# A change to a kernel

A Trainium2 kernel in raw Bass. Each change is traced through the code before it is run; then its result is given, and at the end why.

## The inputs

From the reference program:

~~~python
D_MODEL = 2048
BATCH = 1
SEQ = 256
DEPTH = 2
CTX_LEN = 256
GRID_W = 64
D_MIX = D_MODEL
D_CONV = D_MIX // 2
D_RET = D_MIX - D_CONV
RET_HEADS = 8
RET_HEAD_DIM = D_RET // RET_HEADS
CONV_WIDTH = 3
CHUNK = 128
D_IN = 4 * D_CONV + 4 * D_RET
ROPE_BASE = 10000.0
RET_DECAY_OFFSET = 5.0
EPS = 1e-6
DEPTH_2 = 1
HEAD_DIM = 128
MIX_WIDTH = D_MODEL
N_HEADS_TOTAL = MIX_WIDTH // HEAD_DIM
N_HEADS_SB = N_HEADS_TOTAL // 2
N_HEADS_DIL = N_HEADS_TOTAL - N_HEADS_SB
SB_WIDTH = N_HEADS_SB * HEAD_DIM
DIL_WIDTH = N_HEADS_DIL * HEAD_DIM
IN_WIDTH = 3 * (SB_WIDTH + DIL_WIDTH)
IN_SPLITS = (SB_WIDTH, 2 * SB_WIDTH, 3 * SB_WIDTH, 3 * SB_WIDTH + DIL_WIDTH, 3 * SB_WIDTH + 2 * DIL_WIDTH)
D_FF = -(-8 * D_MODEL // (3 * 256)) * 256
PLI_DIM = 256
BLOCK = 128
DIL_GROUPS = ((128, 1), (512, 4), (2048, 16))
NUM_BUCKETS = 32
MAX_DISTANCE = 2048
RMS_EPS = 1e-6
_first_inputs = second_inputs
_narrow_inputs = second_inputs
_drawn_inputs = setup_inputs
def setup_inputs(seed=0):
    out = dict(first_inputs(seed))
    for name, value in second_inputs(seed + 1).items():
        if name != "x":
            out[name + "_2"] = value
    return out
def setup_inputs(seed=0):
    import zlib
    import numpy as np
    out = dict(_drawn_inputs(seed))
    spreads = {}
    factors = {}
    for name, (base, spread) in spreads.items():
        noise = np.random.default_rng([zlib.crc32(name.encode()), seed]).standard_normal(out[name].shape)
        drawn = base * np.exp(spread * noise) if base else spread * noise
        out[name] = jnp.asarray(drawn.astype(out[name].dtype))
    for name, factor in factors.items():
        out[name] = (out[name] * factor).astype(out[name].dtype)
    return out
~~~

## The kernel

This version passes the check below. Parts that the changes do not touch are left out, as marked.

~~~python
import numpy as np
import concourse.bass as bass
import concourse.mybir as mybir
from contextlib import ExitStack, contextmanager
P = 128
D = 2048
KT = D // P
TOK = 256
HALF = 1024
HEADS = 8
FF = 5632
FKT = FF // P
EPS = 1e-6
SLOTS = 4
LEAD = 3
SIDE_SLOTS = 2
SIDE_CHUNKS = 16
PHASES = [
    ("mod0", 8, 8, 1024), ("in0_conv", 7, 8, 1024), ("in0_ret", 8, 8, 1024),
    ("out0", 4, 8, 1024), ("in1_conv", 8, 8, 1024),
    ("in1_ret", 8, 8, 1024), ("out1", 4, 8, 1024), ("sb", 8, 8, 768), ("dil", 8, 8, 768),
    ("out2", 4, 8, 1024), ("ffn_up", 22, 8, 1024), ("ffn_down", 4, 22, 1024),
    ("proj", 1, 4, 1024), ("gate", 4, 8, 1024),
]
BASE, SHAPE = {}, {}
_n = 0
for _name, _c, _per, _w in PHASES:
    BASE[_name], SHAPE[_name] = _n, (_c, _per, _w)
    _n += _c * _per
PIECES = _n
LAST = 64
SQUARE_AT = {1: [0], 2: [1, 2], 3: [3, 4], 4: [5], 5: [6], 6: [7]}
SUM_AT = {4: [0], 5: [1], 6: [2, 3], 7: [4, 5], 8: [6, 7]}
COPY_AT = {8 * i + 8: i for i in range(8)}
TURN_AT = {8 * i + 10: i for i in range(7)}
TURNED_AT = {8 * i + 11: i for i in range(7)}
AFFINE_AT = {28: [(0, 0)], 29: [(0, 1)], 44: [(1, 0)], 45: [(1, 1)], 60: [(2, 0)], 61: [(2, 1)]}
AFFINE_AT = {q - 8: v for q, v in AFFINE_AT.items()}
HIGH_AT = {q + 1: v for q, v in AFFINE_AT.items()}
LOW_AT = {q + 2: v for q, v in AFFINE_AT.items()}
X_AT = {12: 0, 13: 1, 14: 2, 15: 3, 16: 4, 18: 5, 25: 6, 27: 7, 29: 8, 31: 9, 43: 10, 45: 11, 47: 12, 56: 13, 58: 14, 60: 15}
A_AFTER = {20: 0, 28: 1, 36: 2, 44: 3, 52: 4, 60: 5}
BANK_AFTER = {24 + 8 * j + 2 * t: (j, t) for j in range(5) for t in range(4)}
LINKS = {'pool_ret': 1, 'act_in0_conv': 7, 'act_in0_ret': 7, 'act_out0': 4, 'act_in1_conv': 0, 'act_in1_ret': 0, 'act_sb': 8, 'act_dil': 8, 'act_ffn_up': 0, 'act_gate': 0, 'dve_mod0': 0, 'dve_in0_conv': 11, 'dve_in0_ret': 14, 'dve_out0': 0, 'dve_mod1': 0, 'dve_in1_conv': 6, 'dve_in1_ret': 6, 'dve_sb': 8, 'dve_dil': 10, 'dve_ffn_up': 0, 'dve_gate': 2, 'pe_mod0': 0, 'pe_in0_conv': 0, 'pe_in0_ret': 0, 'pe_out0': 0, 'pe_mod1': 0, 'pe_in1_conv': 0, 'pe_in1_ret': 0, 'pe_sb': 0, 'pe_dil': 0, 'pe_ffn_up': 0, 'pe_gate': 0}
# ... lines 45 to 51 stand in the diff
MATS = ["ident", "ones"]
ATTN_MATS = ["later"]
WIDE = ["cos", "sin", "dpos", "dneg", "dscale", "dctxf", "dctxb"]
def shape_constants():
    i = np.arange(P)
    mats = {
        "ident": np.eye(P), "later": i[:, None] > i[None, :], "ones": np.ones((P, P)),
    }
    f = 32
    inv = (np.float32(10000.0) ** (-np.arange(f, dtype=np.float32) / np.float32(f))).astype(np.float32)
    pos = np.arange(TOK)
    ang = np.stack([(pos // 64), (pos % 64)], 1).astype(np.float32)[:, :, None] * inv
    cos = np.cos(ang.astype(np.float32)).astype(np.float32)
    sin = np.sin(ang.astype(np.float32)).astype(np.float32)
    cos = np.stack([cos, cos], 2).reshape(TOK, 128)
    sin = np.stack([-sin, sin], 2).reshape(TOK, 128)
    rows = lambda a: np.concatenate([a, a], 1).reshape(2, P, 256).transpose(1, 0, 2).reshape(P, 512)
    key = (np.arange(2)[None, :, None] * P + i[:, None, None])
    q = np.arange(TOK)[None, None, :]
    d = q - key
    wide = {
        "cos": rows(cos), "sin": rows(sin), "dpos": np.maximum(d, 0), "dneg": np.maximum(-d, 0),
        "dscale": (1 + (d == 0)) * np.float32(P ** -0.5), "dctxf": q + TOK - key, "dctxb": TOK - q + key,
    }
    earlier = (key < q).astype(np.float32).reshape(P, 512)
    earlier = np.concatenate([earlier[:, 0:256], earlier[:, 384:512]], 1)
    n = np.arange(384)
    dist = 255 - n
    dd = np.maximum(dist, 0)
    big = 16 + (np.log(np.maximum(dd, 1).astype(np.float32) / np.float32(16)) / np.float32(np.log(128.0))
                * np.float32(16)).astype(np.int32)
    bucket = np.where(dd < 16, dd, np.minimum(big, 31))
    onehot = (np.arange(32)[:, None] == bucket[None, :]) & (dist >= 0)[None, :]
    times = (dist <= 128).astype(int) + (dist % 4 == 0) + (dist % 16 == 0)
    times = np.where(dist >= 0, times, 0)
    add = np.where(times > 0, np.log(np.maximum(times, 1)), -1e30)
    f32 = lambda a: np.ascontiguousarray(a, np.float32)
    return (f32(np.concatenate([mats[m] for m in MATS], 1)),
            f32(np.concatenate([wide[m].reshape(P, 512) for m in WIDE], 1)),
            f32(np.concatenate([-earlier, earlier] + [mats[m] for m in ATTN_MATS], 1)),
# ... lines 92 to 95 left out
    def link(self, ins):
        self.n += 1
        ins.then_inc(self.sem, 1)
        self.eng.wait_ge(self.sem, self.at + self.total + self.n)
# ... lines 100 to 109 left out
        body(1, 1)
        pairs = (chunks - 2) // 2
        with eng.Fori(0, pairs) as i, chain.turn(key, i, pairs):
            body(2 * i + 2, 0)
            body(2 * i + 3, 1)
        return
    if not paired:
        looped = 4 if key.endswith("_ret") else chunks - 1
        with eng.Fori(0, looped) as i, chain.turn(key, i, looped):
            body(i + 1, 1)
        for c in range(looped + 1, chunks):
            body(c, 1)
        return
    pairs = (chunks - 2) // 2
    if pairs > 1:
        with eng.Fori(0, pairs) as i, chain.turn(key, i, pairs):
            body(2 * i + 1, 1)
            body(2 * i + 2, 0)
    else:
        body(1, 1)
        body(2, 0)
    body(chunks - 1, 1)
def build(nc, a, out):
    F32, F32R = mybir.dt.float32, mybir.dt.float32r
    ALU, ACT, AX = mybir.AluOpType, mybir.ActivationFunctionType, mybir.AxisListType
    ds = bass.ds
    top = ExitStack()
    sb = lambda scope, n, shape, dt=F32: scope.enter_context(nc.sbuf_tensor(n, shape, dt))
    scratch = nc.dram_tensor("bias_by_distance", [HEADS, 8, 384], F32, kind="Internal").ap()
    gate_rows = nc.dram_tensor("gate_rows", [3, KT, P], F32, kind="Internal").ap()
    with top:
        X = sb(top, "X", [P, 4 * D])
        raw = sb(top, "raw", [P, SLOTS, 1024])
        w_hi = sb(top, "w_hi", [P, SLOTS, 1024], F32R)
        w_lo = sb(top, "w_lo", [P, SLOTS, 1024], F32R)
        mats = sb(top, "mats", [P, len(MATS) * P])
        cols = sb(top, "cols", [P, NCOLS])
        ssq = sb(top, "ssq", [P, 4, 4])
        rstd = sb(top, "rstd", [P, 4])
        rstd_root = sb(top, "rstd_root", [P, 4])
# ... lines 150 to 158 stand in the diff
        a_raw = sb(first, "a_raw", [P, 2, 1024])
        a_hi = sb(first, "a_hi", [P, 2, 1024], F32R)
        a_lo = sb(first, "a_lo", [P, 2, 1024], F32R)
        first.close()
        gates = sb(layer, "gates", [P, 2, D])
        wide = sb(layer, "wide", [P, len(WIDE) * 512])
        lg = sb(layer, "lg", [P, 32])
        cvec = sb(layer, "cvec", [P, 2 * KT + P])
        c_parts = sb(layer, "c_parts", [P, 4 * KT + P], F32R)
        modT = sb(layer, "modT", [P, 2, 32])
        side_raw = gates[:, 0, :].rearrange("p (s n) -> p s n", s=SIDE_SLOTS)
        side_acc = gates[:, 1, 0:1024].rearrange("p (v n) -> p v n", v=2)
        side_junk = gates[:, 1, 1024:1024 + P]
        side_cols = sb(layer, "side_cols", [P, 2, 4])
        sideT = sb(layer, "sideT", [P, 2, 64])
        mod_a = sb(layer, "mod_a", [P, 2, KT])
        u = sb(layer, "u", [P, 4, 512])
        qk = sb(layer, "qk", [P, 2, 256])
        qT = sb(layer, "qT", [P, 512])
        kT = sb(layer, "kT", [P, 512])
        scores = sb(layer, "scores", [P, 2560])
        sT = scores[:, 0:1024].rearrange("p (b q) -> p b q", b=4)
        zr = scores[:, 1024:1536].rearrange("p (t n) -> p t n", t=4)
        decay = scores[:, 1536:2560].rearrange("p (b q) -> p b q", b=4)
        rot = sT[:, 2:4, :]
        sTc = qk
        g = scores[:, 0:1024][:, 0:516].rearrange("p (b n) -> p b n", b=2)
        dtmp = sb(layer, "dtmp", [P, 512])
        acc = decay[:, 0:2, :].rearrange("p b q -> p (b q)")
        stats = sb(layer, "stats", [P, 4, 6])
        mv = sb(layer, "mv", [P, 4, 2])
        root = sb(layer, "root", [P, 4])
        msb = sb(layer, "msb", [P, 512])
# ... lines 192 to 197 stand in the diff
        u2s = sb(attn, "u2", [P, 2, 2, 384])
        on = sb(attn, "on", [P, 2, 128])
        hjunk = sb(attn, "hjunk", [P, P])
        rsums = sb(attn, "rsum", [P, 2, 2])
        hsq = sb(attn, "hsq", [P, 2])
        hroot = sb(attn, "hroot", [P, 2])
        hr = sb(attn, "hr", [P, 2])
        rmax = sb(attn, "rmax", [P, 2])
        spare = sb(attn, "spare", [P, 116])
        mixrow = sb(attn, "mixrow", [P, D])
        maskd = sb(attn, "maskd", [P, 2 * 384 + len(ATTN_MATS) * P])
        onehot = sb(attn, "onehot", [32, 384])
        relb = sb(attn, "relb", [32, HEADS])
        dadd = sb(attn, "dadd", [HEADS, 384])
        ext = sb(attn, "ext", [HEADS, 384])
        qkT = sb(attn, "qkT", [P, 512])
        t1 = sb(attn, "t1", [P, 384])
        t2 = sb(attn, "t2", [P, 384])
        t3 = sb(attn, "t3", [P, 384])
        t4 = sb(attn, "t4", [P, 384])
        aT = sb(attn, "aT", [P, 384])
        attn.close()
        block2 = ExitStack()
        h_hi = sb(block2, "h_hi", [P, KT * 256], F32R)
        h_lo = sb(block2, "h_lo", [P, KT * 256], F32R)
        xs2 = sb(block2, "xs2", [P, 2, 512])
        inv_row = sb(block2, "inv_row", [P, 256])
        ffn = ExitStack()
        f_hi = sb(ffn, "f_hi", [P, FKT * 256], F32R)
        f_lo = sb(ffn, "f_lo", [P, FKT * 256], F32R)
        ffn.close()
        pli = ExitStack()
        sig = sb(pli, "sig", [P, 2, 512])
        ptok = sb(pli, "ptok", [P, 2 * 256])
        p_hi = sb(pli, "p_hi", [P, 2 * 256], F32R)
        p_lo = sb(pli, "p_lo", [P, 2 * 256], F32R)
        pp = sb(pli, "pp", [P, 2, D])
        pli.close()
        block2.close()
        late = ExitStack()
        frow = sb(late, "frow", [P, D])
        late.close()
        fs, ff = xs2[:, 0, :], xs2[:, 1, :]
        diag = [fs[:, 0:P], fs[:, P:2 * P]]
        main = [top.enter_context(nc.psum_tensor(f"main{i}", [P, 512], F32)) for i in range(4)]
        aux = [top.enter_context(nc.psum_tensor(f"aux{i}", [P, 512], F32)) for i in range(4)]
        S = {}
        def sem(name):
            if name not in S:
                S[name] = top.enter_context(nc.semaphore(name))
            return S[name]
        raw_in = [sem(f"raw_in{i}") for i in range(SLOTS)]
        side_in = [sem(f"side_in{i}") for i in range(SIDE_SLOTS)]
        hi_split, lo_split = sem("hi_split"), sem("lo_split")
        eaten = sem("eaten")
# ... lines 253 to 259 stand in the diff
                  "rt_qa rt_kd rt_s rt_sT rt_o rt_v rt_sq rt_n rt_yT rt_y out_x x_in gate_row x_grp pre_sq mask_in "
                  "bT bT2 bT3 bT4 bT5 mix_in fr_in pt_in p_ready px_h pj_done bank_done a_T a_qk a_z s_l s_lk s_lat s_s s_e a_aT a_o "
                  "a_sq a_n a_yT a_y d_L d_p d_pT d_r f_g f_s f_p inv_d inv_T inv_in f_hi f_lo bank0_done fin_sq fin_x gt_x stored out_sq").split():
            sem(n)
        s = S
        mat = lambda n: mats[:, MATS.index(n) * P:(MATS.index(n) + 1) * P]
        amat = lambda n: maskd[:, 768 + ATTN_MATS.index(n) * P:768 + (ATTN_MATS.index(n) + 1) * P]
        wd = lambda n: wide[:, WIDE.index(n) * 512:(WIDE.index(n) + 1) * 512]
        wd3 = lambda n: wd(n).rearrange("p (b q) -> p b q", b=2)
        col = lambda n, j=0: cols[:, ds(COLS[n] + j, 1)]
        colv = lambda n, w: cols[:, COLS[n]:COLS[n] + w]
        x3 = X[:, :].rearrange("p (t d) -> p t d", t=4)
        rr = X[:, 2 * D:4 * D].rearrange("p (t d) -> p t d", t=2)
        y_of = [X[:, :].rearrange("p (k n) -> p k n", n=512),
                X[:, 2 * D:4 * D].rearrange("p (k n) -> p k n", n=256)]
        tokens = [4, 2]
        by_act = {"in0_conv", "in0_ret", "in1_conv", "in1_ret", "sb", "dil", "out2", "ffn_down", "gate"}
        done_a, done_d, na, nd = {}, {}, 1, 1
        for name, c, per, w in PHASES:
            done_a[name], done_d[name] = na, nd
            evacuated = {"mod0": 0, "in0_conv": 8, "proj": 0}.get(name, c)
            nd += evacuated
            na += evacuated if name in by_act else 0
        bank_by_bank = {"in0_conv": (0, 0), "in0_ret": (8, 8), "out0": (16, 16), "in1_conv": (16, 28), "in1_ret": (24, 36)}
        paired = {n: n not in ("in0_conv", "in0_ret", "in1_ret", "out0") for n, *_ in PHASES}
        follows = {n: None for n, *_ in PHASES}
        for (before, *_), (n, *_) in zip(PHASES, PHASES[1:]):
            follows[n] = before if paired[before] and paired[n] and n != "gate" and before != "proj" else None
        banks = {"in0_ret": 0, "out0": 24, "in1_ret": 36}
        def part_width(name, k):
            return 768 if name == "sb" or name == "dil" and k < 8 - LEAD else 1024
        def chunk_end(name, c):
            if name == "in0_conv":
                return BASE[name] + c * SHAPE[name][1]
            return BASE[name] + (c + 1) * SHAPE[name][1]
        xs4 = [qk[:].rearrange("p t n -> p (t n)"), qT[:], kT[:], dtmp[:]]
        def conv_bank(L, par, i):
            return (main[i], 0) if L == 0 else (main[2 * par + i % 2], 256 * (i // 2))
        def conv_psum(L, par, i):
            bank, c0 = conv_bank(L, par, i)
# ... lines 300 to 347 left out
        block = top.enter_context(nc.Block())
# ... lines 349 to 359 left out
        def _(sp):
            sp.dma_start(msb[:, 0:2 * KT], a["cc"]).then_inc(s["cx"], 16)
            for name, chunks, per, w in PHASES:
# ... lines 363 to 372 left out
                                sp.dma_start(a_raw[:, j % 2, :], a["w_first"][j, :, :]).then_inc(a_in[j % 2], 16)
                def fetch_side(piece, side_slot, first=False):
                    if first:
                        sp.wait_ge(s["a_eaten"], 8)
                    else:
                        sp.wait_ge(s["side_used"], piece + 2)
                    sp.dma_start(side_raw[:, side_slot, :], a["w_side"][piece, :, :]).then_inc(side_in[side_slot], 16)
                def fetch_group(group, late=None):
                    for slot in range(SLOTS):
                        fetch(group, slot)
                        if late is not None:
                            for m in range(late_first[late + slot], late_first[late + slot] + late_counts[late + slot]):
                                fetch_side(m, m % SIDE_SLOTS)
                        elif name in side_first and not (name == "in0_conv" and isinstance(group, int) and group == 0):
                            g = group + side_first[name] // SLOTS - 1
                            fetch_side(SLOTS * g + slot, slot % SIDE_SLOTS, isinstance(g, int) and g == 0 and slot < SIDE_SLOTS)
                groups = chunks * per // SLOTS
                fetch_group(0, 20 if name == "out0" else None)
                begun = 1
                if name == "in0_conv":
                    fetch_group(1)
                    begun = 2
                looped = 11 if name == "in0_ret" else groups
                if name == "mod0":
                    for g in range(1, groups):
                        fetch_group(g)
                elif groups > 1:
                    with sp.Fori(begun, looped) as i:
                        fetch_group(i)
                for group in range(looped, groups):
                    fetch_group(group, 4 * (group - 11))
            for c in range(4):
                for t in range(2):
                    sp.wait_ge(s["gt_x"], 2 * c + t + 1)
                    sp.dma_start(out[t * P:(t + 1) * P, c * 512:(c + 1) * 512], x3[:, t, c * 512:(c + 1) * 512]).then_inc(s["stored"], 16)
            sp.wait_ge(s["stored"], 128)
        @block.gpsimd
        def _(pool):
            ch = Chain(pool, s["pool_chain"])
            pool.dma_start(cols[:], a["cols"]).then_inc(s["loads_c"], 16)
# ... lines 413 to 418 stand in the diff
                W = T * P
                Y = y_of[L]
                if L == 0:
                    pool.wait_ge(s["a_eaten"], 8)
                else:
                    pool.wait_ge(s["rt_y"], 9)
                ch.link(nc.gpsimd.memset(g[:, :, 0:1], 0.0))
                ch.link(nc.gpsimd.memset(g[:, :, 257:258], 0.0))
                nc.gpsimd.memset(acc[:], 0.0).then_inc(s["cv_q"], 1)
                pool.wait_ge(s["cv_q"], 9 * L + 1)
                if L == 0:
                    pool.dma_start(wide[:], a["wide"]).then_inc(s["wide_in"], 16)
                with pool.Fori(0, 8) as e, ch.turn("pool_conv", e, 8):
                    pool.wait_ge(s["cv_y"], 8 * L + e + 1)
                    ch.link(nc.gpsimd.tensor_tensor(out=squares(W), in0=kT[:, 0:W], in1=kT[:, 0:W], op=ALU.mult))
                    nc.gpsimd.tensor_tensor(out=acc[:, 0:W], in0=acc[:, 0:W], in1=squares(W), op=ALU.add).then_inc(s["cv_q"], 1)
                    pool.wait_ge(s["cv_q"], 9 * L + e + 2)
                if L == 0:
                    pool.wait_ge(s["wide_in"], 16)
                with pool.Fori(0, 8) as e, ch.turn("pool_ret", e, 8):
                    dflat = scores[:, 1536:2560]
                    pool.wait_ge(s["rt_e"], 8 * L + e + 1)
                    nc.gpsimd.tensor_tensor(out=dflat[:, 512:1024], in0=dflat[:, 512:1024], in1=dtmp[:], op=ALU.mult).then_inc(s["rt_dz"], 1)
                    pool.wait_ge(s["rt_dz"], 8 * L + e + 1)
                    ch.link(nc.gpsimd.tensor_tensor(out=dflat[:, 512:1024], in0=dflat[:, 512:1024], in1=wd("dscale"), op=ALU.mult))
                    pool.wait_ge(s["rt_ec"], 8 * L + e + 1)
                    nc.gpsimd.tensor_tensor(out=dflat[:, 0:512], in0=dflat[:, 0:512], in1=dtmp[:], op=ALU.add).then_inc(s["rt_D"], 1)
                    pool.wait_ge(s["rt_D"], 8 * L + e + 1)
                if L == 0:
                    pool.wait_ge(s["mg_d"], 1)
                    pool.dma_start(gate_rows.rearrange("r j p -> j r p"), msb[0:KT, 0:3 * P].rearrange("j (r p) -> j r p", r=3)).then_inc(s["mg_w"], 16)
                    pool.wait_ge(s["mg_w"], 16)
                    for b in range(2):
                        pool.dma_start(gates[:, b, :], gate_rows[b, :, :].rearrange("j p -> (j p)").partition_broadcast(P)).then_inc(s["mg_in"], 16)
                    pool.wait_ge(s["p_lo_ready"], 8)
                    pool.wait_ge(s["p_hi_ready"], 8)
                    pool.dma_start(x3[:, 0:2, :], a["x"].rearrange("(t p) d -> p t d", p=P)).then_inc(s["x_in"], 16)
                    pool.dma_start(x3[:, 2:4, :], a["ctx"].rearrange("(t p) d -> p t d", p=P)).then_inc(s["x_in"], 16)
                    pool.wait_ge(s["out_x"], 16)
                    pool.dma_start(gates[:, 1, :], a["rows"][0, :].partition_broadcast(P)).then_inc(s["gate_row"], 16)
# ... lines 459 to 478 left out
        def _(act):
            ch = Chain(act, s["act_chain"])
# ... lines 481 to 490 left out
            def phase(name, head, epi, last=False):
# ... lines 492 to 508 left out
                body(0, 0, head)
# ... lines 510 to 515 left out
            def side_columns(chunk):
                act.wait_ge(s["side_sum"], chunk + 2)
                act.wait_ge(s["side_T"], chunk + 1)
# ... lines 519 to 525 left out
                ins.then_inc(s["side_col"], 1)
# ... lines 527 to 538 left out
            def sqrt_table():
                ch.link(A(table[:], col("eps"), ACT.Sqrt))
            def norm_root(n, T, scale=1.0 / D):
                act.wait_ge(s["norm_sum"], n + 1)
                A(rstd_root[:, 0:T], rstd[:, 0:T], ACT.Sqrt, bias=col("eps"), scale=scale).then_inc(s["norm_root"], 1)
# ... lines 544 to 570 left out
            def mix_group(kg, k):
                if k == 2:
                    act.wait_ge(s["x_grp"], kg + 1)
                    for t in range(2):
                        ins = A(dtmp[:], xf[t][:], ACT.Square, accum_out=ssq_fin[:, t, kg:kg + 1])
# ... lines 576 to 578 left out
                if k == 4:
                    act.wait_ge(s["xT_ready"], 5 + kg)
                    for kk in range(4):
                        kt = 4 * kg + kk
                        bank, c0 = norm_bank(2, kg, kk)
                        ins = A(mix_hi[:, kt * 256:(kt + 1) * 256], bank[:, c0:c0 + 256], ACT.Copy, scale=mix_a[:, kt:kt + 1])
# ... lines 585 to 603 left out
            def conv(L, e, par, k):
                W = tokens[L] * P
                if k == 0:
                    act.wait_ge(eaten, chunk_end(f"in{L}_conv", e))
                    act.wait_ge(s["cv_done"], 8 * L + e + 1)
                    A(qT[:, 0:W], conv_psum(L, par, 0), ACT.Copy).then_inc(s["half_a"], 1)
                    A(scores[:, 1024:1536][:, 0:W], conv_psum(L, par, 2), ACT.Silu).then_inc(free_a, 1)
            def conv_root(L):
                act.wait_ge(s["cf_s"], L + 1)
                A(dtmp[:, 0:tokens[L] * P], aux[0][:, 0:tokens[L] * P], ACT.Sqrt, bias=col("eps"), scale=1.0 / HALF).then_inc(s["cf_q"], 1)
            def ret(L, e, k):
                T = tokens[L]
                if k == 0:
                    act.wait_ge(s["rt_y"], 8 * L + e + 1)
                    for t in range(0, 4, 2):
# ... lines 619 to 621 left out
                        if t == 0:
                            ins.then_inc(s["half_a"], 1)
# ... lines 624 to 633 left out
                if k == 6:
                    act.wait_ge(s["rt_v"], 8 * L + e + 1)
                    A(root[:, 0:T], mv[:, 0:T, 1], ACT.Sqrt, bias=col("eps")).then_inc(s["rt_sq"], 1)
# ... lines 637 to 691 left out
            def back(name, e, par, k):
# ... lines 693 to 696 left out
                if k == 4:
# ... lines 698 to 703 left out
                    A(hroot[:], hsq[:], ACT.Sqrt, bias=col("eps"), scale=1.0 / P).then_inc(s["a_sq"], 1)
# ... lines 705 to 756 left out
            parts = c_parts[:, 0:4 * KT].rearrange("p (k f) -> p k f", f=4)
            pairs = cvec[:, 0:2 * KT].rearrange("p (k f) -> p k f", f=2)
            ch.link(A(cvec[:, 0:2 * KT], msb[:, 0:2 * KT], ACT.Silu))
            A(c_parts[:, 4 * KT:4 * KT + P], cvec[:, 2 * KT:2 * KT + P], ACT.Copy)
# ... lines 761 to 763 left out
            for q in range(LAST - LEAD):
# ... lines 765 to 768 left out
                if q == 10:
                    act.wait_ge(s["loads_c"], 32)
                    act.wait_ge(s["norm_sum"], 1)
                    A(zflat, aux[2][:, :], ACT.Sqrt, bias=col("eps"), scale=1.0 / D).then_inc(s["norm_root"], 1)
# ... lines 773 to 776 left out
                if q == 31:
                    act.wait_ge(s["loads_p"], 16)
# ... lines 779 to 821 left out
            def sb_start(k):
# ... lines 823 to 826 left out
                if k == 6:
                    act.wait_ge(s["norm_sum"], 4)
                    A(rstd_root[:, 0:2], sum_fin[:], ACT.Sqrt, bias=col("eps"), scale=1.0 / D).then_inc(s["norm_root"], 1)
            phase("sb", sb_start, lambda e, par, k: head_steps(front, back, "sb", e, par, k))
# ... lines 831 to 839 left out
            phase("ffn_up", lambda k: prepare(5, ln("ffnpre"), k), ffn_up)
# ... lines 841 to 857 left out
            prepare(7, ln("pli"), 0, (0,))
            split(first + 1, (first + 1) % SLOTS)
            proj_out(1)
            prepare(7, ln("pli"), 0, (1,))
# ... lines 862 to 865 left out
            phase("gate", lambda k: prepare(7, ln("pli"), k, () if k == 0 else None), gate, last=True)
            gate(3, 1, 0)
        @block.vector
        def _(dve):
            ch = Chain(dve, s["dve_chain"])
# ... lines 871 to 876 left out
            def phase(name, head, epi, last=False):
# ... lines 878 to 897 left out
                body(0, 0, head)
# ... lines 899 to 911 left out
            def gate_turn():
                dve.wait_ge(s["mg_s"], 1)
                V.tensor_copy(out=msb[0:KT, 0:3 * P], in_=aux[0][0:KT, 0:3 * P]).then_inc(s["mg_d"], 1)
            def side_piece(chunk, k):
                m = 8 * chunk + k
                dve.wait_ge(s["side_used"], m + 3)
                dve.wait_ge(side_in[k % SIDE_SLOTS], 8 * (m - k % SIDE_SLOTS) + 16)
                if k == 0:
                    dve.wait_ge(s["side_sum"], chunk if isinstance(chunk, int) and chunk > 12 else chunk + 1)
# ... lines 921 to 931 left out
                ins.then_inc(s["side_used"], 1)
            def side_end(chunk):
                dve.wait_ge(s["side_col"], chunk + 1)
                n = 1 if isinstance(chunk, int) and chunk in only_x else 2
                V.tensor_tensor(out=sideT[:, 0:n, ds(4 * chunk, 4)], in0=side_cols[:, 0:n, :],
                                in1=cols[:, ds(COLS["bside"] + 4 * chunk, 4)].unsqueeze(1).to_broadcast([P, n, 4]), op=ALU.add).then_inc(s["side_T"], 1)
# ... lines 938 to 985 left out
            def mix_group(kg, k):
# ... lines 987 to 995 left out
                if k == 5:
                    norm_step(3, 2, None, mix_hi, mix_lo, lambda b, kt: mix_a[:, kt:kt + 1], None, kg)
# ... lines 998 to 1032 left out
            def conv(L, e, par, k):
# ... lines 1034 to 1037 left out
                if k == 0:
                    dve.wait_ge(eaten, chunk_end(f"in{L}_conv", e))
                    V.tensor_copy(out=u[:, 1, 0:W], in_=conv_psum(L, par, 1)).then_inc(s["half_d"], 1)
                    dve.wait_ge(s["half_a"], bank_by_bank[f"in{L}_conv"][0] + e + 1)
# ... lines 1042 to 1049 left out
                if k == 4:
                    dve.wait_ge(s["half_d"], bank_by_bank[f"in{L}_conv"][1] + e + 1)
# ... lines 1052 to 1060 left out
            def ret(L, e, k):
# ... lines 1062 to 1064 left out
                if k == 0:
                    for t in (1, 3):
# ... lines 1067 to 1072 left out
                        if t == 1:
                            ins.then_inc(s["half_d"], 1)
# ... lines 1075 to 1117 left out
                if k == 7:
                    dve.wait_ge(s["rt_yT"], n + 1)
                    V.tensor_scalar(out=y_of[L][:, ds(8 + e, 1), :].rearrange("p a n -> p (a n)"), in0=aux[2][:, 0:W], scalar1=col(f"retn{L}", e),
# ... lines 1121 to 1130 left out
            def out_layer(L, e, par, k):
                T = tokens[L]
                if k == 0:
# ... lines 1134 to 1136 left out
                    for t in range(T):
# ... lines 1138 to 1141 left out
                        if L == 0 and t < 3:
                            ins.then_inc(s["half_d"], 1)
# ... lines 1144 to 1148 left out
                        V.tensor_tensor(out=xt, in0=xt, in1=u[:, t, :], op=ALU.add).then_inc(s["out_x"], 1)
# ... lines 1150 to 1180 left out
            def back(name, e, par, k):
# ... lines 1182 to 1196 left out
                if k == 7:
                    dve.wait_ge(s["a_yT"], n + 1)
                    V.tensor_scalar(out=y_of[1][:, ds(n, 1), :].rearrange("p a n -> p (a n)"), in0=aux[0][:, 0:256], scalar1=col("head", n), scalar2=None,
# ... lines 1200 to 1229 left out
            def up_start(k):
                prepare(5, ln("ffnpre"), residual, k)
# ... lines 1232 to 1250 left out
            for n in ("side_T", "cv_done", "rt_y", "rt_sT", "a_y", "f_lo"):
                dve.sem_inc(s[n], 1)
            dve.sem_inc(free_d, 1)
            dve.sem_inc(s["side_used"], 3)
            V.memset(cvec[:, 2 * KT:2 * KT + P], 0.0).then_inc(s["cz"], 1)
            dve.wait_ge(s["csplit"], 1)
            parts = c_parts[:, 0:4 * KT].rearrange("p (k f) -> p k f", f=4)
            pairs = cvec[:, 0:2 * KT].rearrange("p (k f) -> p k f", f=2)
# ... lines 1259 to 1261 left out
            def turned(i):
                kg, first = i // 2, 16 if i % 2 == 0 else 0
                dve.wait_ge(s["md_T"], i + 1)
                if i == 0:
                    dve.wait_ge(s["loads_c"], 32)
# ... lines 1267 to 1286 left out
                dve.wait_ge(s["a_hi_split"], j + 1)
                V.tensor_tensor(out=a_lo[:, j % 2, :], in0=a_raw[:, j % 2, :], in1=a_hi[:, j % 2, :].bitcast(F32), op=ALU.subtract).then_inc(s["a_lo_split"], 1)
            def first_low(kg, half):
                n = 2 * kg + half
                dve.wait_ge(s["tmp_d"], n + 1)
                dve.wait_ge(s["h_hi_ready"], n + 1)
                cs = slice(n * 1024, (n + 1) * 1024)
                V.tensor_tensor(out=act_lo[:, cs], in0=u[:, 2 * half:2 * half + 2, :].rearrange("p t n -> p (t n)"), in1=act_hi[:, cs].bitcast(F32),
                                op=ALU.subtract).then_inc(s["h_ready"], 1)
            for q in range(LAST - LEAD):
                if q == 11:
                    dve.wait_ge(s["norm_root"], 1)
                    V.reciprocal(out=dtmp[:], in_=zflat).then_inc(s["norm_rstd"], 1)
                if q in X_AT:
                    if X_AT[q] == 0:
                        dve.wait_ge(s["norm_rstd"], 1)
                    tile = X[:, X_AT[q] * 512:(X_AT[q] + 1) * 512]
                    V.tensor_tensor(out=tile, in0=tile, in1=dtmp[:], op=ALU.mult).then_inc(s["x_scaled"], 1)
                if q in TURNED_AT:
                    turned(TURNED_AT[q])
                for kg, half in AFFINE_AT.get(q, ()):
                    first_affine(kg, half)
                for kg, half in LOW_AT.get(q, ()):
                    first_low(kg, half)
                if q == 32:
                    dve.wait_ge(s["lgx"], 1)
                    V.tensor_scalar(out=lg[:], in0=lg[:], scalar1=-1.0, scalar2=None, op0=ALU.mult).then_inc(s["lgd"], 1)
                split(q + LEAD, (q + LEAD) % SLOTS)
                if q + LEAD in A_AFTER:
                    a_split(A_AFTER[q + LEAD])
            a_split(6)
            turned(7)
            for half in range(2):
                first_affine(3, half)
            for half in range(2):
                first_low(3, half)
            split(LAST, 0)
            a_split(7)
            for p in (LAST + 1, LAST + 2):
                split(p, p % SLOTS)
# ... lines 1327 to 1333 stand in the diff
                phase("in1_conv", lambda k: [layer_step(1, a_layer, b_layer, kg) for kg in norm_groups(k)], lambda e, par, k: conv(1, e, par, k))
            norm = 0
            for L in range(2):
                T = tokens[L]
                if L == 0:
                    dve.wait_ge(s["a_eaten"], 8)
                    phase("in0_conv", lambda k: conv(0, 0, 0, k), lambda e, par, k: conv(0, e + 1, par, k))
                else:
                    start_layer1()
                def ret_start(k):
                    conv(L, 7, 1, k)
                    if k == 7:
                        conv_rstd(L)
                        dve.wait_ge(s["wide_in"], 16)
                phase(f"in{L}_ret", ret_start, lambda e, par, k: ret(L, e, k))
                def out_step(L, e, par, k):
                    out_layer(L, e, par, k)
                    if L == 1:
                        mix_group(e, k)
                        if (e, k) == (0, 4):
                            dve.wait_ge(s["bT2"], 1)
                            V.tensor_tensor(out=ext[:], in0=aux[3][0:HEADS, 0:384], in1=dadd[:], op=ALU.add).then_inc(s["bT3"], 1)
                phase(f"out{L}", lambda k: run_out_head(L, k, lambda j: ret(L, 7, j), lambda j: branch(j, L), lambda: side_end(SIDE_CHUNKS - 1),
                                                        gate_turn),
                      lambda e, par, k: out_step(L, e, par, k))
                if L == 0:
                    out_layer(L, 3, 1, 0)
                norm += 1
            ln = lambda name: (lambda b, kt: col(name, kt))
            def sb_start(k):
                if k == 0:
                    out_layer(1, 3, 1, 0)
                mix_group(3, k)
                if k == 5:
                    dve.wait_ge(s["out_sq"], 8)
                    norm_sum(2, 2, rstd)
                    dve.wait_ge(s["fin_sq"], 4)
                    ch.link(V.tensor_reduce(out=sum_fin[:], in_=ssq_fin[:], axis=AX.X, op=ALU.add))
                    ch.link(V.tensor_tensor(out=sum_fin[:], in0=sum_fin[:], in1=rstd[:, 0:2], op=ALU.mult))
                    V.tensor_tensor(out=sum_fin[:], in0=sum_fin[:], in1=rstd[:, 0:2], op=ALU.mult).then_inc(s["norm_sum"], 1)
                if k == 7:
                    dve.wait_ge(s["norm_root"], 4)
                    ch.link(V.reciprocal(out=sum_fin[:], in_=rstd_root[:, 0:2]))
                    V.tensor_tensor(out=scale_h[:, 0:2], in0=sum_fin[:], in1=rstd[:, 0:2], op=ALU.mult).then_inc(s["norm_rstd"], 1)
# ... lines 1378 to 1382 left out
                head_steps(front, back, "sb", e, par, k)
# ... lines 1384 to 1418 left out
            phase("gate", lambda k: prepare(7, ln("pli"), residual, k), gate, last=True)
            gate(3, 1, 0)
        @block.tensor
        def _(pe):
            ch = Chain(pe, s["act_chain"])
            mm = nc.tensor.matmul
            tr = lambda o, i: nc.tensor.transpose(o, i, mat("ident"))
            def piece(name, c, cs, k, parts, tw):
# ... lines 1427 to 1442 left out
                for t, (bank, c0, c1, stat) in enumerate(parts):
# ... lines 1444 to 1447 left out
                    if k == 0 and by_bank:
                        a0, d0 = bank_by_bank[name]
                        if name == "out0":
                            pe.wait_ge(s["half_d"] if t < 3 else free_d, d0 + 3 * c - 2 + t if t < 3 else done_d[name] + c)
                        elif t % 2 == 0:
                            pe.wait_ge(s["half_a"] if t == 0 else free_a, a0 + before if t == 0 else done_a[name] + before)
                        else:
                            pe.wait_ge(s["half_d"] if t == 1 else free_d, d0 + before if t == 1 else done_d[name] + before)
# ... lines 1456 to 1470 left out
            def phase(name, head, epi, parts, tw=512, last=False, ready=None):
                chunks, per, w = SHAPE[name]
                def body(c, cs, step):
                    for k in range(per):
# ... lines 1475 to 1478 left out
                        if name == "in0_ret" and isinstance(c, int):
# ... lines 1480 to 1483 left out
                            if (c, k) == (7, 1):
                                pe.wait_ge(s["side_T"], 16)
                        if k == 1 and (name == "in0_ret" or name == "in0_conv" and cs > 0):
                            pe.wait_ge(s["side_T"], side_first[name] // 8 + c + 1)
# ... lines 1488 to 1491 left out
                body(0, 0, head)
# ... lines 1493 to 1509 left out
            def gate_turn():
                pe.wait_ge(s["rt_sT"], 9)
                pe.wait_ge(s["side_T"], SIDE_CHUNKS + 1)
                for r, (v, first) in enumerate(((0, 0), (1, 0), (0, 48))):
                    ins = tr(aux[0][0:KT, r * P:(r + 1) * P], sideT[:, v, first:first + KT])
                ins.then_inc(s["mg_s"], 1)
            def side_total(chunk):
                pe.wait_ge(s["side_used"], 8 * chunk + 11)
# ... lines 1518 to 1522 left out
                ins.then_inc(s["side_sum"], 1)
# ... lines 1524 to 1637 left out
            pe.sem_inc(s["side_sum"], 1)
            def first_sum(h):
                if h == 0:
                    pe.wait_ge(s["loads_c"], 32)
# ... lines 1642 to 1650 left out
            def a_bank(j, t):
# ... lines 1652 to 1655 left out
                for i in range(2):
                    kt, w0 = 2 * j + i, i * 512 + sec * P
                    for n, (x, w_part) in enumerate(((act_hi, a_hi), (act_hi, a_lo), (act_lo, a_hi))):
                        ins = mm(main[t][:, :], w_part[:, j % 2, w0:w0 + P], x[:, kt * 512:(kt + 1) * 512],
                                 start=(kt == 0 and n == 0), stop=(kt == KT - 1 and n == 2))
# ... lines 1661 to 1663 left out
            for q in range(LAST):
# ... lines 1665 to 1672 left out
                for j in range(2):
                    kt = 2 * k + j
                    for w_part in (w_hi, w_lo):
                        ins = mm(aux[i % 2][:, :], c_parts[:, 4 * kt:4 * kt + P], w_part[:, q % SLOTS, j * 512:(j + 1) * 512],
                                 start=(kt == 0 and w_part is w_hi), stop=(kt == KT - 1 and w_part is w_lo))
# ... lines 1678 to 1687 left out
            for L in range(2):
# ... lines 1689 to 1706 left out
                def ret_last(j):
                    if L == 0 and j == 3:
                        pe.wait_ge(s["side_T"], SIDE_CHUNKS + 1)
# ... lines 1710 to 1731 left out
            sb_step = lambda e, par, k: head_steps(front, back, "sb", e, par, k)
# ... lines 1733 to 1777 left out
                    pe.wait_ge(s["h_ready"], 4 * prep_index(7) + k // 2 + 1)
            phase("gate", gate_start, lambda e, par, k: None, two(h_hi, h_lo), last=True)
def kernel(**inputs):
    import concourse.bacc as bacc
    from concourse.bass_utils import run_bass_kernel_spmd
    x = {k: np.asarray(v) for k, v in inputs.items()}
    def pieces(w, groups):
        k, n = w.shape
        parts = w.reshape(k // 256, 2, P, n)
        return np.stack([parts[..., g].transpose(0, 2, 1, 3).reshape(k // 256, P, -1) for g in groups]) \
                 .reshape(-1, P, 2 * len(groups[0]))
    span = lambda a, n: np.arange(a, a + n)
    plain = lambda first, n: [span(first + 512 * c, 512) for c in range(n)]
    arrays = {}
    arrays["w_mod0"] = pieces(x["w_mod"][0], [span((2048 if i % 2 == 0 else 0) + 512 * (i // 2), 512) for i in range(8)])
    conv0 = pieces(x["w_in"][0], [np.concatenate([span(i * HALF + h * P, P) for i in range(4)]) for h in range(8)])
    arrays["w_first"] = conv0[:8]
    arrays["cc"] = np.stack([x["c"][0].reshape(-1, P).T, x["c_ctx"].reshape(-1, P).T], 2).reshape(P, 2 * KT)
    arrays["w_side"] = np.concatenate([pieces(x["w_mod"][0], plain(4096, 4)), pieces(x["w_mod"][1], plain(0, 12))])
    for L in range(2):
        w = x["w_in"][L]
        for half, name in ((0, "conv"), (4 * HALF, "ret")):
            arrays[f"w_in{L}_{name}"] = pieces(w, [np.concatenate([span(half + i * HALF + h * P, P) for i in range(4)]) for h in range(8)])
    arrays["w_in0_conv"] = conv0[8:]
    for L in range(2):
        arrays[f"w_out{L}"] = pieces(x["w_out"][L], plain(0, 4))
    w = x["w_in_2"][0]
    for half, name in ((0, "sb"), (3 * HALF, "dil")):
        arrays[f"w_{name}"] = pieces(w, [np.concatenate([span(half + i * HALF + h * P, P) for i in range(3)]) for h in range(8)])
    arrays["w_out2"] = pieces(x["w_out_2"][0], plain(0, 4))
    arrays["w_ffn_up"] = pieces(x["w_gate_up_2"][0], [np.concatenate([span(256 * c, 256), span(FF + 256 * c, 256)]) for c in range(22)])
    arrays["w_ffn_down"] = pieces(x["w_down_2"][0], plain(0, 4))
    arrays["w_proj"] = pieces(x["w_pli_proj_2"][0], plain(0, 4))
    arrays["w_gate"] = pieces(x["w_pli_gate_2"][0], plain(0, 4))
    column = lambda v: v.reshape(-1, P).T
    vec = []
    for name in COLS:
        L = int(name[-1]) if name[-1] in "01" else 0
        vec.append({
# ... lines 1817 to 1828 stand in the diff
    arrays["xT"] = np.concatenate([x["x"][0], x["ctx"][0]], 0).T.reshape(KT, P, 512).transpose(1, 0, 2).reshape(P, KT * 512)
    arrays["pT"] = x["p_2"][0, 0].T.reshape(2, P, TOK).transpose(1, 0, 2).reshape(P, 2 * TOK)
    arrays["rel_bias"] = x["rel_bias_2"]
    for name, v in zip(("mats", "wide", "maskd", "onehot", "dadd"), shape_constants()):
        arrays[name] = v
    nc = bacc.Bacc("TRN2", target_bir_lowering=False, num_devices=1)
    send, aps = {}, {}
    for name, v in arrays.items():
        send["in_" + name] = np.ascontiguousarray(v)
        aps[name] = nc.dram_tensor("in_" + name, v.shape, mybir.dt.float32, kind="ExternalInput").ap()
    out = nc.dram_tensor("out", (TOK, D), mybir.dt.float32, kind="ExternalOutput").ap()
    build(nc, aps, out)
    r = run_bass_kernel_spmd(nc, [send], core_ids=[0])
    return r.results[0]["out"].reshape(1, TOK, D)
~~~

## The check

Each version is built for the chip and then run in the instruction-level simulator with its race detector on. The run must end, and the outputs must be finite and agree with the reference within bounds. A version can fail by a data race, a semaphore race, a deadlock, NaN or inf, wrong values, a read of memory that it has not written, or a refusal by the build. The simulator fills memory that was never written with NaN and refuses most reads of bytes that still belong to an earlier tile. The race detector takes semaphore waits and drains, with what follows from them, as order. Queue order serves between TensorE's matmuls and transposes, except in the row-tile case below; on another engine it does not order a compute instruction's write after an earlier compute instruction's read, whatever the distance. It also counts as data races, when nothing orders them, two engines on one PSUM bank and 32-partition quadrant, reads included; two matmuls from different row tiles of one tiling mode into one bank and quadrant; and two Pool instructions in which different Q7 cores both read or both write the same 16 partitions, the cores being counted from each operand's start partition. A wait on an engine's compute instruction covers its earlier compute instructions. Most reads of SBUF or PSUM bytes last written under another tensor's name are refused, padding included.

## Change 1, to the kernel above

~~~diff
--- before.py
+++ after.py
@@ -45,7 +45,7 @@
 COLS, _n = {}, 0
 for _name, _w in [("norm0", 16), ("norm1", 16), ("bmod0", 32), ("bside", 64), ("convw0", 24),
                   ("convw1", 24), ("convn0", 8), ("convn1", 8), ("retn0", 8), ("retn1", 8),
-                  ("fin", 16), ("mixpre", 16), ("head", 16), ("ffnpre", 16), ("pli", 16), ("eps", 1)]:
+                  ("mixpre", 16), ("head", 16), ("ffnpre", 16), ("pli", 16), ("eps", 1)]:
     COLS[_name] = _n
     _n += _w
 NCOLS = _n
@@ -150,9 +150,10 @@
         table = sb(top, "table", [P, 1])
         scale_h = sb(top, "scale_h", [P, 4])
         layer = ExitStack()
-        mix_a = sb(top, "mix_a", [P, KT])
-        ssq_fin = sb(top, "ssq_fin", [P, 2, 4])
-        sum_fin = sb(top, "sum_fin", [P, 8])[:, 0:2]
+        mix_a = sb(layer, "mix_a", [P, KT])
+        ssq_fin = sb(layer, "ssq_fin", [P, 2, 4])
+        sum_fin = sb(layer, "sum_fin", [P, 8])[:, 0:2]
+        fin_cols = sb(layer, "fin_cols", [P, KT])
         act_hi = sb(layer, "act_hi", [P, KT * 512], F32R)
         act_lo = sb(layer, "act_lo", [P, KT * 512], F32R)
         first = ExitStack()
@@ -192,6 +193,7 @@
         layer.close()
         bias = scores[:, 0:2048].rearrange("p (h n) -> p h n", h=HEADS)
         attn = ExitStack()
+        edge = sb(attn, "edge", [P, 48])
         quarters = sb(attn, "quarters", [P, 4, KT * 256], F32R)
         mix_hi, mix_lo = quarters[:, 1, :], quarters[:, 3, :]
         o_hi, o_lo = quarters[:, 0, :], quarters[:, 2, :]
@@ -253,7 +255,7 @@
         a_in = [sem(f"a_in{i}") for i in range(2)]
         x_cols = [sem(f"x_cols{i}") for i in range(4)]
         free_a, free_d = sem("free_a"), sem("free_d")
-        for n in ("side_col half_a half_d side_used side_sum side_T loads_c loads_p act_chain dve_chain pool_chain "
+        for n in ("side_col half_a half_d side_used side_sum side_T loads_c loads_p loads_f act_chain dve_chain pool_chain "
                   "consts lgx lgd cx cz csplit a_hi_split a_lo_split a_eaten sq_done sq_used x_scaled md_c md_T md_d mg_s mg_d mg_w mg_in mg1_in norm_sum norm_root norm_rstd xs_a xs_d tmp_a tmp_d "
                   "wide_in xT_ready h_hi_ready h_ready cv_y cv_q cv_done cf_s cf_q cf_r y_scaled "
                   "p_hi_ready p_lo_ready rt_dz rt_e rt_ec stats_done msb_read act_pause rt_D rt_rope rt_z rt_T "
@@ -413,6 +415,7 @@
             pool.dma_start(mats[:], a["mats"]).then_inc(s["loads_c"], 16)
             for kg in range(4):
                 pool.dma_start(X[:, kg * 2048:(kg + 1) * 2048], a["xT"][:, kg * 2048:(kg + 1) * 2048]).then_inc(x_cols[kg], 16)
+            pool.dma_start(fin_cols[:], a["fin_cols"]).then_inc(s["loads_f"], 16)
             pool.dma_start(lg[:], a["decays"].partition_broadcast(P)).then_inc(s["loads_p"], 16)
             for L in range(2):
                 T = tokens[L]
@@ -1327,7 +1330,8 @@
             def start_layer1():
                 for b in range(2):
                     ch.link(V.scalar_tensor_tensor(out=mod_a[:, b, :], in0=sideT[:, b, 32:48], scalar=1.0, in1=colv("norm1", 16), op0=ALU.add, op1=ALU.mult))
-                ch.link(V.tensor_tensor(out=mix_a[:], in0=colv("fin", 16), in1=colv("mixpre", 16), op=ALU.mult))
+                dve.wait_ge(s["loads_f"], 16)
+                ch.link(V.tensor_tensor(out=mix_a[:], in0=fin_cols[:], in1=colv("mixpre", 16), op=ALU.mult))
                 dve.sem_inc(s["consts"], 1)
                 dve.wait_ge(s["out_sq"], 4)
                 norm_sum(1, 4, rstd)
@@ -1817,12 +1821,13 @@
             "norm": lambda: column(x["norm_w"][L]), "bmod": lambda: column(x["b_mod"][0][:4096]),
             "bside": lambda: column(np.concatenate([x["b_mod"][0][4096:], x["b_mod"][1]])),
             "convw": lambda: column(x["conv_w"][L].reshape(-1)), "convn": lambda: column(x["conv_norm_w"][L]),
-            "retn": lambda: column(x["ret_norm_w"][L]), "fin": lambda: column(x["final_norm_w"]), "mixpre": lambda: column(x["ln_mix_pre_2"][0]),
+            "retn": lambda: column(x["ret_norm_w"][L]), "mixpre": lambda: column(x["ln_mix_pre_2"][0]),
             "head": lambda: column(x["ln_head_2"][0]), "ffnpre": lambda: column(x["ln_ffn_pre_2"][0]),
             "pli": lambda: column(x["ln_pli_2"][0]),
             "eps": lambda: np.full((P, 1), EPS, np.float32),
         }[name.rstrip("01")]())
     arrays["cols"] = np.concatenate(vec, 1)
+    arrays["fin_cols"] = column(x["final_norm_w"])
     arrays["rows"] = np.stack([x["final_norm_w"], x["ln_mix_post_2"][0], x["ln_ffn_post_2"][0]])
     arrays["decays"] = np.stack([x["ret_decay_f"], x["ret_decay_b"]], 1).reshape(32)
     arrays["x"], arrays["ctx"] = x["x"][0], x["ctx"][0]
~~~

### Trace

1. The hunks in order.
 - COLS drops "fin" (16 columns). NCOLS shrinks, and later offsets ("mixpre", "head", "ffnpre", "pli", "eps") move down by 16.
 - mix_a, ssq_fin and sum_fin move from scope top to scope layer, and fin_cols [P, 16] joins them, all ahead of act_hi.
 - edge [P, 48] becomes the first tensor of scope attn, ahead of quarters.
 - Semaphore loads_f is added.
 - Pool issues one more DMA, a["fin_cols"] into fin_cols, with loads_f +16.
 - start_layer1 on DVE waits loads_f >= 16, and mix_a is computed from fin_cols.
 - The host drops the "fin" vector and adds arrays["fin_cols"].

2. COLS widths. Before: 16+16+32+64+24+24+8+8+8+8+16+16+16+16+16+1 = 289. After: 273. The host builds `vec` by `for name in COLS`, so `arrays["cols"]` is [128, 273], matching `cols`. `col` and `colv` look offsets up by name. Is "fin" still asked for? The printed reader was only `colv("fin", 16)` in start_layer1, and it is replaced. `ln("ffnpre")`, `ln("pli")`, `col("head", n)` and `col("eps")` all survive. Among printed lines no stale name remains; the omitted ones cannot be checked.

3. Addresses. Let E be the old start of act_hi. cols loses 64 bytes per partition (1156 to 1092; in 32-byte units 1184 to 1120, again 64). The three moved tensors take 64+32+32 = 128 bytes from top. The layer scope therefore starts at E-192. It then holds mix_a 64, ssq_fin 32, sum_fin 32 and fin_cols 64, which is 192. act_hi is back at E, and every later layer tensor and the end of layer are unchanged, so no space question arises there.

4. Scope attn also starts at E-192, because layer is closed first. edge is 48*4 = 192 bytes, so quarters starts at E as before. All overlaps between layer tensors and attn tensors (mix_hi at E+16384 over the upper half of act_hi, and the rest) are byte for byte the old ones. edge lies exactly over mix_a, ssq_fin, sum_fin and fin_cols.

5. Are mix_a and the sums destroyed before their last reads, now that an attn tensor shares their bytes? The last uses come in the head of phase "sb". `mix_group(3, k)` reads `mix_a[:, kt:kt + 1]` at ACT k=4 and in DVE `norm_step(3, 2, None, mix_hi, mix_lo, ...)` at k=5. `sum_fin` is written at DVE k=5, read by ACT's Sqrt at k=6, and rewritten and read by DVE at k=7. By then maskd, quarters and others are being filled, but no printed line writes `edge`, and quarters begins above it. Those bytes were last written under the names mix_a, ssq_fin and sum_fin, and are read under them. The suspicion closes on `edge = sb(attn, "edge", [P, 48])`.

6. Scope block2 has no such pad: h_hi now starts at E-192, over mix_a. h_hi is [E-192, E+16192), h_lo [E+16192, E+32576), xs2 [E+32576, E+36672), and inv_row and f_hi follow 192 bytes lower than before.
 Who could still read mix_a? h_hi is filled in prepare(5), in the ffn_up head, after sb, dil and out2. ACT's mix_a read precedes its mix_hi results, and DVE's read precedes its mix_lo results. Those feed the sb matmuls, whose `eaten` counts gate the later evacuations. The old kernel needed that chain too, as the new h_hi still mostly covers the old o_hi. ACT queue order alone would not order the h_hi write after ACT's read; the path through PE and back does.
 ssq_fin closes through `dve.wait_ge(s["fin_sq"], 4)`. sum_fin closes through norm_root 4 and the norm_rstd increment on its last reader.

7. New partial overlaps from the 192-byte shift. The first 48 columns of h_lo now lie on the last 48 columns of o_hi (kt 15), where h_lo used to sit wholly on mix_hi. out2 reads o_hi kt 15 at k=7 of its last chunk. Does h_lo kt 0 get written before that? The group-wise preparation takes its values from PE transposes (`xT_ready`, with `h_ready` after), as in `act.wait_ge(s["xT_ready"], 5 + kg)` in mix_group. Transposes for the ffn_up head stand after all out2 matmuls in PE program order. The Trainium skill's TensorE page says matmuls start and complete in program order, and a wait on an instruction covers the earlier ones. So h writes follow the last o_hi read. The body of prepare is left out, so the exact wait is not visible, but h_hi kt 0 already overwrote o_hi kt 0, which chunk 3 reads, and a residual of the last out2 chunk must exist before its norm.
 xs2 now touches the last 192 bytes of mix_hi, whose readers end with dil, earlier than o_lo's readers. Its remaining bytes lie on o_lo as before.
 f_hi spans E+37696 to E+82752, over quarters, the small attn tensors up to mixrow's end at E+82048, and the first 704 bytes of maskd. The old f_hi spanned E+37888 to E+82944, so mixrow was already covered fully, and out2 has consumed mixrow by ffn_up. frow and h_hi share a start in both versions.

8. fin_cols. Writer: `pool.dma_start(fin_cols[:], a["fin_cols"]).then_inc(s["loads_f"], 16)`. The host array is `column(x["final_norm_w"])`: 2048 to (16,128), transposed to [128,16], equal to the tile. The loop over `arrays` makes the DRAM tensor. The destination is SBUF fp32, 64-byte rows, legal from Pool. No earlier tensor uses those bytes: layer opens there and `first` lies above act_lo.

9. loads_f is raised by this DMA only, 0 to 16, and waited on once, at 16. The DMA skill page says only the full 16 means all data landed, and that shared semaphores in flight are the hazard; neither arises. The DMA waits on nothing from DVE, and Pool issues it before any Pool wait in the printed lines, so the DVE wait cannot close a cycle. An extra DMA between x_cols and lg delays lg slightly but keeps its own loads_p count.

10. start_layer1. The number of `ch.link` calls is unchanged (2 for mod_a, 1 for mix_a), so chain counts and LINKS hold. The new wait sits between links and changes no count. `tensor_tensor` reads fin_cols and colv("mixpre", 16), both [P,16] fp32 SBUF at partition 0, so no quadrant mismatch. colv data was waited for at `loads_c` 32. The link's wait completes before `dve.sem_inc(s["consts"], 1)`, so a consumer waiting on consts sees mix_a. The product final_norm times ln_mix_pre is the same value as before.

11. Semaphore total: the long list gives roughly 140 names, plus about 20 explicit ones, so one more stays under the 256 on the core (the Trainium skill's architecture page), of which some are reserved.

12. Weighing. The riskiest new access is mix_a and sum_fin being read in the sb head while attn tensors are live. It closes on the unwritten 192-byte edge, which matches 64+32+32+64. Second is the 192-byte drop of block2 against o_hi, closed by PE order ahead of the ffn_up transposes. The residual doubt is an unseen line that reuses ssq_fin or "fin" later. The forecast is a pass.

Verdict before the run: it passes the check (chance of passing: 85 in 100).

### Result

The version passed the check. It also gave the right result on a Trainium2 chip.

## Why change 1 passed

A near version failed with a data race:

~~~text
RaceCondition: Single-core race (core 0)
WRITE(maskd) without proper synchronization with prior op WRITE(gates) that updates gate_row to 16, but this WRITE only waited on gate_row >= 0. Both are SDMA packets (numbered per (queue, engine) ring, over the whole run, in the order their producers registered them): prior is packets on SWDGE queue 0 (qPoolDynamic) engines 0,1,2,3,4,5,6,7,8,9,10,11,12,13,14,15 (#14 on engine 0); current is packets on SWDGE queue 0 (qPoolDynamic) engines 0,1,2,3,4,5,6,7,8,9,10,11,12,13,14,15 (#19 on engine 0): same ring (engine 0), but no packet from #14 up to (not including) #19 carries DMB or WB, and a bit  [cut]
[cut]
~~~

From that version to this one:

~~~diff
--- before.py
+++ after.py
@@ -194,4 +194,5 @@
         bias = scores[:, 0:2048].rearrange("p (h n) -> p h n", h=HEADS)
         attn = ExitStack()
+        edge = sb(attn, "edge", [P, 48])
         quarters = sb(attn, "quarters", [P, 4, KT * 256], F32R)
         mix_hi, mix_lo = quarters[:, 1, :], quarters[:, 3, :]
~~~

The easy place to break is the start of scope `attn`. `layer` now opens 192 bytes lower: 64 from `cols` and 128 from `mix_a`, `ssq_fin` and `sum_fin`. `fin_cols` brings `act_hi` and `gates` back to their old places. For `attn` only `edge = sb(attn, "edge", [P, 48])`, 192 bytes, does so.

Measured from `act_hi`, with sizes rounded up to 32 bytes, `gates` occupies 65536 to 81920. With `edge`, `quarters` starts at 0, `mixrow` ends at 82048, and `maskd` starts there, 128 bytes above `gates`. Without it `maskd` starts at 81856, on the last 64 bytes of `gates`.

The near version lacks that line, and its message names this pair: WRITE(maskd) against the prior WRITE(gates) that updates `gate_row`. That is `pool.dma_start(gates[:, 1, :], a["rows"][0, :].partition_broadcast(P))`. The message says that the later write only waited on gate_row >= 0, and that both are on the same ring. The rule that decides is in the message and on the DMA skill page: a shared ring does not order two writes; a wait for the full completion count does. The `maskd` load is not printed, so its missing wait is known from the message. Here the bytes are disjoint, so none is needed.

The trace in hindsight. The forecast was right. Step 4 decided it: `edge` is 48*4 = 192 bytes, so `quarters` and all that follows keep their old addresses. That closes the real risk, though only in general terms; `maskd` against `gates` was never named. Step 12 ranked the `mix_a` and `sum_fin` reads first, while the near version's run failed on the `maskd` write. Step 7 already had mixrow's end at E+82048, 128 bytes past the end of `gates`. One count is off: step 11 gives the long list roughly 140 names, but it holds 122 with `loads_f`, and 17 explicit ones bring the total to 139; the conclusion, under the 256 on the core, of which some are reserved, stands. Recounted: 289 and 273 columns, the 192-byte shift, and `f_hi` from E+37696 to E+82752 all hold. Steps 2, 6 and 7 leaned on left-out lines, among them the body of prepare; the pass settles in the checker the doubts about a stale "fin", a later use of `ssq_fin`, and `h_lo` over `o_hi`.

To carry over. When tensors move between stacked SBUF scopes, recompute where every sibling scope starts and which neighbours each DMA destination now overlaps, down to tens of bytes; a DMA write that newly touches an earlier DMA's destination needs to be ordered after it, for instance by a wait on that DMA's full count, even on the same ring.
